# A change to a kernel

A Trainium2 kernel in Tile. Each change is traced through the code before it is run; then its result is given, and at the end why.

## The inputs

From the reference program:

~~~python
D_MODEL = 1024
BATCH = 1
SEQ = 512
DEPTH = 1
CHUNK = 64
GMLP_GROUPS = 8
GMLP_GROUP_DIM = 64
GMLP_WIDTH = GMLP_GROUPS * GMLP_GROUP_DIM
GMLP_BLOCK = 128
DIFF_HEADS = 8
DIFF_QK_DIM = 64
DIFF_V_DIM = 2 * DIFF_QK_DIM
DIFF_QK_WIDTH = DIFF_HEADS * 2 * DIFF_QK_DIM
DIFF_WIDTH = DIFF_HEADS * DIFF_V_DIM
Q_BLOCK = 128
N_GROUPS = 4
EXPERTS_PER_GROUP = 8
N_EXPERTS = N_GROUPS * EXPERTS_PER_GROUP
EXPERT_TOPK = 2
EXPERT_HIDDEN = 512
DISPATCH_BLOCK = 256
ALPHA = (2.0 * DEPTH) ** 0.25
BETA = (8.0 * DEPTH) ** -0.25
LN_EPS = 1e-5
RMS_EPS = 1e-5
OFF_U = 0
OFF_V = OFF_U + GMLP_WIDTH
OFF_Q = OFF_V + GMLP_WIDTH
OFF_K = OFF_Q + DIFF_QK_WIDTH
OFF_VAL = OFF_K + DIFF_QK_WIDTH
OFF_GA = OFF_VAL + DIFF_WIDTH
OFF_GB = OFF_GA + D_MODEL
IN_WIDTH = OFF_GB + D_MODEL
kernel_name = 'hybrid_gmlp_diffattn_hmoe_deepnorm'
~~~

The reference program's inputs, by name, type and shape:

~~~text
x: float32 [1, 512, 1024]
w_in: float32 [1, 1024, 6144]
b_in: float32 [1, 6144]
sg_ln_g: float32 [1, 512]
sg_ln_b: float32 [1, 512]
sg_w: float32 [1, 8, 128, 128]
sg_b: float32 [1, 8, 128]
w_branch_a: float32 [1, 512, 1024]
lam_q1: float32 [1, 64]
lam_k1: float32 [1, 64]
lam_q2: float32 [1, 64]
lam_k2: float32 [1, 64]
subln_g: float32 [1, 128]
w_branch_b: float32 [1, 1024, 1024]
w_out: float32 [1, 1024, 1024]
ln1_g: float32 [1, 1024]
ln1_b: float32 [1, 1024]
w_group: float32 [1, 1024, 4]
b_group: float32 [1, 4]
w_expert: float32 [1, 1024, 32]
b_expert: float32 [1, 32]
w_gate: float32 [1, 32, 1024, 512]
w_up: float32 [1, 32, 1024, 512]
w_down: float32 [1, 32, 512, 1024]
ln2_g: float32 [1, 1024]
ln2_b: float32 [1, 1024]
~~~

## The kernel

This version passes the check below. Parts that the changes do not touch are left out, as marked.

~~~python
import math
from contextlib import ExitStack
import concourse.bass as bass
import concourse.tile as tile
from concourse import mybir
from concourse.bass import ds
from concourse._compat import with_exitstack
F32 = mybir.dt.float32
F32R = mybir.dt.float32r
BF = mybir.dt.bfloat16
F16 = mybir.dt.float16
I32 = mybir.dt.int32
# ... lines 13 to 17 left out
T = 512
D = 1024
NT = 4
HEADS = 8
E = 32
FF = 512
# ... lines 24 to 31 left out
OFF_Q, OFF_K, OFF_VAL, OFF_GA, OFF_GB = 1024, 2048, 3072, 4096, 5120
# ... lines 33 to 35 left out
def hybrid_block(ctx: ExitStack, tc: tile.TileContext, x, w_in, b_in, sg_ln_g, sg_ln_b, sg_w, sg_b,
                 w_branch_a, lam_q1, lam_k1, lam_q2, lam_k2, subln_g, w_branch_b, w_out,
# ... lines 38 to 41 left out
    V, S, G, P = nc.vector, nc.scalar, nc.gpsimd, nc.tensor
    psum = ctx.enter_context(tc.tile_pool(name="psum", bufs=1, space=PS))
    def bank(tag):
        return psum.tile([128, 512], F32, name="ps_" + tag, tag=tag, bufs=4)
# ... lines 46 to 48 left out
    const = ctx.enter_context(tc.tile_pool(name="const", bufs=1, side="left"))
    ident = const.tile([128, 128], F32, name="ident")
    G.memset(ident, 0.0)
    G.affine_select(out=ident, in_=ident, pattern=[[-1, 128]], compare_op=OP.not_equal, fill=1.0,
                    base=0, channel_multiplier=1)
    eps_c = const.tile([128, 1], F32, name="eps_c")
    G.memset(eps_c, EPS)
    def bcast(pool, src, off, n, name, **kw):
        t = pool.tile([128, n], F32, name=name, **kw)
        G.dma_start(t, dram(src, off, [[0, 128], [1, n]]))
        return t
    RS = const.tile([128, NT, E], F32, name="RS")
    O1 = const.tile([128, NT, E], F32, name="O1")
# ... lines 62 to 64 left out
    big = mkpool(ctx, "big", "right")
    def slot(tag, dtype=F32, shape=(128, 4, 512)):
# ... lines 67 to 73 left out
        elif tag[0] == "S":
# ... lines 75 to 78 left out
    def split(src, hi, lo):
        S.copy(hi, src)
        V.tensor_sub(lo, src, hi.bitcast(F32))
    wcount = [0]
    def wunit(parts, nsplit=3):
        return wsplit(wload(parts), nsplit)
    def wload(parts):
        raw = big.tile([128, 2, 512], F32, name="wraw", tag="raw", bufs=2)
        c = 0
        for src, row0, ld, col0, n in parts:
            nc.sync.dma_start(raw[:, :, c:c + n], dram(src, row0 * ld + col0, [[ld, 128], [128 * ld, 2], [1, n]]))
            c += n
        return raw
    def wsplit(raw, nsplit=3):
        w = slot(f"W{wcount[0] % nsplit}", F32R, [128, 2] + list(raw.shape[1:]))
        wcount[0] += 1
        split(raw, w[:, 0], w[:, 1])
        return w[:, 0], w[:, 1]
    def mm3(o, lh, ll, rh, rl, first, last):
        P.matmul(o, lhsT=lh, rhs=rh, start=first, stop=False)
        P.matmul(o, lhsT=lh, rhs=rl, start=False, stop=False)
        P.matmul(o, lhsT=ll, rhs=rh, start=False, stop=last)
    for i in range(2):
        big.tile([128, 2, 512], F32, name="wraw", tag="raw", bufs=2)
    W_ = [slot(f"W{i}", F32R) for i in range(3)]
    X = [slot(f"X{i}", F32R) for i in range(4)]
    O = [slot(f"O{i}") for i in range(4)]
    xT = [(X[d // 2][:, 2 * (d % 2)], X[d // 2][:, 2 * (d % 2) + 1]) for d in range(8)]
    oT = []
# ... lines 108 to 111 left out
    def transpose_x(d, xs):
        pt = bank("w")
        for t in range(NT):
            P.transpose(pt[:, t * 128:(t + 1) * 128], xs[:, t], ident)
        split(pt, *xT[d])
# ... lines 117 to 127 left out
    G.iota(dist, pattern=[[-1, 512]], base=384, channel_multiplier=1, allow_small_or_imprecise_dtypes=True)
    S.activation(dist, dist, AF.Abs)
# ... lines 130 to 137 left out
    bcol = const.tile([128, 49], F32, name="bcol")
    sub8 = const.tile([128, 1], F32, name="sub8")
    def bias_columns():
        pb = bank("w")
        P.transpose(pb[:, :49], brow, ident[:49, :49])
        V.tensor_copy(bcol, pb[:, :49])
        V.tensor_scalar(sub8, bcol[:, 48:49], 1.0 - LAM_INIT, None, op0=OP.mult)
# ... lines 145 to 147 left out
    for i, src in enumerate((lam_q1, lam_k1, lam_q2, lam_k2)):
        G.dma_start(lq[:, i, :], dram(src, 0, [[0, 128], [1, 64]]))
    def lambda_value():
# ... lines 151 to 154 left out
        S.activation(lexp, lsum, AF.Exp)
        V.tensor_scalar(lam, lexp[:, 0:1], lexp[:, 1:2], LAM_INIT, op0=OP.subtract, op1=OP.add)
    unit_list = []
    for u in range(4):
        for k2 in range(4):
            unit_list.append([(w_in, k2 * 256, 6144, OFF_Q + u * 256, 256), (w_in, k2 * 256, 6144, OFF_K + u * 256, 256)])
        unit_list += [u * 8 + k4 for k4 in range(2)]
    for part in (1, 0):
        unit_list += [[(w_in, k2 * 256, 6144, part * 512, 512)] for k2 in range(4)]
    uraw, usplit = {}, {}
    def unit_load(i):
        if i >= len(unit_list) or i in uraw:
            return
        parts = unit_list[i]
        if isinstance(parts, int):
            u, k4 = divmod(parts, 8)
            uraw[i] = big.tile([128, 4, 256], F32, name="wraw", tag="raw", bufs=2)
            nc.sync.dma_start(uraw[i], dram(w_in, k4 * 512 * 6144 + OFF_VAL + u * 256,
                                            [[6144, 128], [128 * 6144, 4], [1, 256]]))
        else:
            uraw[i] = wload(parts)
    steps = []
    def later(n, *fs):
        while len(steps) < n:
            steps.append([])
        steps[n - 1] += fs
    def step():
        if steps:
            for f in steps.pop(0):
                f()
    def unit_hi(i):
        w = slot(f"W{wcount[0] % 3}", F32R, [128, 2] + list(uraw[i].shape[1:]))
        wcount[0] += 1
        S.copy(w[:, 0], uraw[i])
# ... lines 189 to 196 left out
    def project_qk(u):
        acc = [bank("acc") for _ in range(4)]
        xs = {}
        for k2 in range(4):
            i = 6 * u + k2
            if u == 0:
                if k2 == 0:
# ... lines 204 to 211 left out
                if k2 < 2:
                    xs.update({d: load_x(d) for d in range(2 * k2 + 4, 2 * k2 + 6)})
                if k2 < 3:
                    unit_load(k2 + 2)
                    for d in range(2 * k2 + 2, 2 * k2 + 4):
                        transpose_x(d, xs[d])
                if k2 == 2:
                    bias_columns()
            hi, lo = unit(i)
            for c in range(4):
                for kk in range(2):
                    k = 2 * k2 + kk
                    cs = slice(c * 128, (c + 1) * 128)
                    mm3(acc[c], hi[:, kk, cs], lo[:, kk, cs], xT[k][0], xT[k][1], k == 0, k == 7)
                if k2 == 3:
                    take_qk(u, c, acc[c])
                step()
    qk = {}
    def take_qk(u, c, ps):
# ... lines 231 to 235 left out
        hi = qp.tile([128, T], F32R, name="qh" if c < 2 else "kh", bufs=2)
        lo = qp.tile([128, T], F32R, name="ql", bufs=2) if c < 2 else kl
        b = bcol[:, 8 * (1 + c // 2) + h:8 * (1 + c // 2) + h + 1]
        S.activation(hi, ps, AF.Identity, bias=b)
        V.scalar_tensor_tensor(lo, ps, b, hi.bitcast(F32), op0=OP.add, op1=OP.subtract)
        if c < 2:
            moves = ((QS[0:64, 0], hi[0:64]), (QS[64:128, 0], lo[0:64]),
                     (QS[64:128, 1], hi[64:128]), (QS[0:64, 1], lo[64:128]))
        else:
            moves = ((K1[0:64, 0], hi[0:64]), (K1[64:128, 0], hi[0:64]),
                     (K1[0:64, 1], hi[64:128]), (K1[64:128, 1], hi[64:128]))
        for dst, src in moves:
            nc.sync.dma_start(dst.bitcast(F32), src.bitcast(F32))
    def project_v(u):
# ... lines 250 to 252 left out
        raw = [bank("acc") for _ in range(2)]
        for k4 in range(2):
            hi, lo = unit(6 * u + 4 + k4)
            for t in range(NT):
                ts = slice(t * 128, (t + 1) * 128)
                o = raw[t // 2][:, (t % 2) * 256:(t % 2) * 256 + 256]
                for kk in range(4):
                    k = 4 * k4 + kk
                    st = k == 0 and t % 2 == 0
                    P.matmul(o, lhsT=xT[k][0][:, ts], rhs=hi[:, kk], start=st, stop=False, skip_group_check=True)
                    P.matmul(o, lhsT=xT[k][0][:, ts], rhs=lo[:, kk], start=False, stop=False, skip_group_check=True)
                    P.matmul(o, lhsT=xT[k][1][:, ts], rhs=hi[:, kk], start=False, stop=k == 7, skip_group_check=True)
                if k4 == 1 and t % 2:
                    t2 = t // 2
                    vf = qp.tile([128, 2, 256], F32, name="vf", bufs=1)
                    V.tensor_tensor(vf, raw[t2].rearrange("p (t c) -> p t c", t=2),
                                    bv[:, None, :].to_broadcast([128, 2, 256]), op=OP.add)
                    later(1, lambda vf=vf, d=slice(2 * t2, 2 * t2 + 2): split(vf, vh[:, d], vl[:, d]))
# ... lines 271 to 273 left out
    def head_bias(h):
        if h < HEADS:
            biases[h] = ap.tile([128, 512], F32, name="bias", tag="bias")
            G.tensor_scalar(biases[h], dist, -8.0 * 2.0 ** -(h + 1), None, op0=OP.mult)
    o32 = []
    def head_steps(base, h, QS, K1, kl, vh, vl, at_once=False):
# ... lines 280 to 282 left out
        def scores(qt):
            nk = 128 * (qt + 1)
            nm = max(nk, 256)
            qs = slice(qt * 128, (qt + 1) * 128)
            sp = [bank("w"), bank("w")]
            for c in range(2):
                P.matmul(sp[c][:, :nm], lhsT=QS[:, c, qs], rhs=K1[:, c, :nm], start=True, stop=False)
                half = slice(c * 64, c * 64 + 64)
# ... lines 291 to 296 left out
        def exps(qt):
            for c in range(2):
                j = qt * 2 + c
                S.activation(ee[qt][c], ee[qt][c], AF.Exp, bias=small["nmx"][:, j:j + 1], scale=-1.0,
                             accum_out=small["sm"][:, j:j + 1])
        def weights(qt):
            j, ra = slice(qt * 2, qt * 2 + 2), small["ra"]
            V.reciprocal(ra[:, j], small["sm"][:, j])
            V.tensor_scalar(ra[:, qt * 2 + 1:qt * 2 + 2], ra[:, qt * 2 + 1:qt * 2 + 2], lam, -1.0, op0=OP.mult, op1=OP.mult)
        def scale(qt):
            ra = small["ra"]
            S.activation(ee[qt][1], ee[qt][1], AF.Copy, scale=ra[:, qt * 2 + 1:qt * 2 + 2])
# ... lines 309 to 311 left out
        def transposed(g):
            pt = bank("w")
# ... lines 314 to 317 left out
            for i, (qt, kt) in enumerate(blocks):
                P.transpose(pt[:, i * 128:(i + 1) * 128], ee[qt][0][:, kt * 128:(kt + 1) * 128], ident)
# ... lines 320 to 323 left out
        def values():
            small["po"] = po = bank("w")
            vs = slice((h % 2) * 128, (h % 2) * 128 + 128)
            plan = ((0, 0, 0, 512), (1, 1, 0, 384), (2, 2, 256, 256), (3, 2, 0, 256))
            for kt, g, c0, n in plan:
                for i, (l, r) in enumerate(((vh, 0), (vh, 1), (vl, 0))):
                    P.matmul(po[:, 512 - n:], lhsT=l[:, kt, vs], rhs=aT[g][r][:, c0:c0 + n],
                             start=kt == 0 and i == 0, stop=kt == 3 and i == 2)
        def finish_head():
            o32.append(O[2 + h // 4][:, h % 4])
            S.copy(o32[h], small["po"])
# ... lines 335 to 347 left out
        for i, qt in enumerate((3, 2, 1, 0)):
            plan += [(i + n, f(g, qt)) for n, g in ((4, differ), (3, scale), (2, weights), (1, exps))]
        for i, g in enumerate((2, 1, 0)):
# ... lines 351 to 354 left out
    def mean_squares(o32):
        pm = bank("w")
        for r in range(2):
            sq = [ap.tile([128, T], F32, name="sq", tag=tag) for tag in ("e30", "e31", "bias", "sq")]
            for c in range(4):
                S.activation(sq[c], o32[4 * r + c], AF.Square)
# ... lines 361 to 364 left out
    def sublayer_norm(o32, pm):
# ... lines 366 to 379 left out
        S.activation(rinv[:, 0], pm, AF.Sqrt, bias=eps_c)
        V.reciprocal(rinv[:, 0], rinv[:, 0])
        S.copy(rms, rinv[:, 0])
        S.activation(rinv[:, 1], rms.bitcast(F32), AF.Copy, scale=low[:, 0:1])
        V.scalar_tensor_tensor(rms, rinv[:, 0], low[:, 1:2], rinv[:, 1], op0=OP.mult, op1=OP.add)
        on = []
        for h in range(HEADS):
            pb = bank("w")
            P.matmul(pb, lhsT=hsel[:, h], rhs=rms, start=True, stop=True)
            on.append(gp.tile([128, T], F32, name="on", bufs=2))
            V.scalar_tensor_tensor(on[h], o32[h], sub8, pb, op0=OP.mult, op1=OP.mult)
            if h % 2:
                O[h // 2] = slot(f"O{h // 2}", F32R)
                for i in range(2):
                    oT.append((O[h // 2][:, 2 * i], O[h // 2][:, 2 * i + 1]))
                    split(on[h - 1 + i], *oT[-1])
    with tc.manual_schedule():
        head_bias(0)
        for u in range(4):
            project_qk(u)
            if u == 0:
                lambda_value()
            vh, vl = project_v(u)
            if u < 3:
                for j in range(2):
                    head_steps(12 * j, 2 * u + j, *qk.pop(2 * u + j), vh, vl)
            else:
                head_steps(0, 6, *qk.pop(6), vh, vl)
    def project_uv(part, dst, manual):
        if part == 0:
            ms.append(mean_squares(o32))
        acc = [bank("acc") for _ in range(NT)]
        buv = bcast(gp1, b_in, part * 512, 512, "buv")
        for k2 in range(4):
            hi, lo = unit(24 + 4 * (1 - part) + k2)
            for t in range(NT):
                ts = slice(t * 128, (t + 1) * 128)
                for kk in range(2):
                    k = 2 * k2 + kk
                    mm3(acc[t], xT[k][0][:, ts], xT[k][1][:, ts], hi[:, kk], lo[:, kk], k == 0, k == 7)
                step()
        for t in range(NT):
            V.tensor_tensor(dst[:, t], acc[t], buv, op=OP.add)
            S.activation(dst[:, t], dst[:, t], AF.Gelu)
    ms = []
    with tc.manual_schedule():
        project_uv(1, vv, True)
        while steps:
            step()
# ... lines 429 to 435 stand in the diff
    zT = [(Z[f // 2][:, 2 * (f % 2)], Z[f // 2][:, 2 * (f % 2) + 1]) for f in range(4)]
    slot("E0")
    gm = ExitStack()
    gp = mkpool(gm, "gp", "left")
    sublayer_norm(o32, pm)
    if "oT" in dbg:
        for h in range(HEADS):
            nc.sync.dma_start(dbg["oT"][h], oT[h][0].bitcast(F32))
            nc.sync.dma_start(dbg["oTl"][h], oT[h][1].bitcast(F32))
    sgg = bcast(gp, sg_ln_g, 0, 512, "sgg")
    sgb = bcast(gp, sg_ln_b, 0, 512, "sgb")
    bsr = gp.tile([8, 128], F32, name="bsr")
    G.dma_start(bsr, sg_b[0])
    pb = bank("w")
    P.transpose(pb[:, :8], bsr, ident[:8, :8])
    bs = gp.tile([128, 8], F32, name="bs")
    V.tensor_copy(bs, pb[:, :8])
    wsr = gp.tile([128, 8, 128], F32, name="wsr")
    nc.sync.dma_start(wsr, sg_w[0].rearrange("g t s -> t g s"))
    G.memset(wsr[0:64, :, 64:128], 0.0)
    wsT = []
    for g in range(2):
        pt = bank("w")
        for i in range(4):
            P.transpose(pt[:, i * 128:(i + 1) * 128], wsr[:, 4 * g + i, :], ident)
        th = gp.tile([128, 4, 128], F32R, name=f"wsh{g}")
        tl = gp.tile([128, 4, 128], F32R, name=f"wsl{g}")
        split(pt.rearrange("p (a b) -> p a b", a=4), th, tl)
        wsT.append((th, tl))
    vvh = gp.tile([128, NT, 512], F32R, name="vvh")
    vvl = gp.tile([128, NT, 512], F32R, name="vvl")
    def norm_stats(pool, src, nchunk, name):
        st = pool.tile([128, nchunk, 6], F32, name=name + "st", bufs=2)
        for i in range(nchunk):
            V.bn_stats(st[:, i], src[:, i * 512:(i + 1) * 512])
        return norm_finish(pool, st, name)
    def norm_finish(pool, st, name):
        mv = pool.tile([128, 2], F32, name=name + "mv", bufs=2)
        V.bn_aggr(mv, st)
        rstd = pool.tile([128, 1], F32, name=name + "rstd", bufs=2)
        S.activation(rstd, mv[:, 1:2], AF.Sqrt, bias=eps_c)
        V.reciprocal(rstd, rstd)
        return mv[:, 0:1], rstd
    for t in range(NT):
        mean, rstd = norm_stats(gp, vv[:, t], 1, "sg")
# ... lines 481 to 483 left out
    for g in range(8):
        pm = bank("w")
        gs = slice(g * 64, (g + 1) * 64)
        po = pm[:, :256].rearrange("p (n c) -> p n c", n=4)
        mm3(po, wsT[g // 4][0][:, g % 4], wsT[g // 4][1][:, g % 4], vvh[:, :, gs], vvl[:, :, gs], True, True)
        V.scalar_tensor_tensor(vv[:, :, gs], po, bs[:, g:g + 1], uu[:, :, gs], op0=OP.add, op1=OP.mult)
    for f in range(4):
        pt = bank("w")
        for t in range(NT):
            P.transpose(pt[:, t * 128:(t + 1) * 128], vv[:, t, f * 128:(f + 1) * 128], ident)
        split(pt, *zT[f])
    if "zT" in dbg:
        for f in range(4):
            nc.sync.dma_start(dbg["zT"][f], zT[f][0].bitcast(F32))
            nc.sync.dma_start(dbg["zTl"][f], zT[f][1].bitcast(F32))
# ... lines 499 to 504 left out
    S_ = [slot(f"S{i}", F32R) for i in range(4)]
# ... lines 506 to 512 left out
    rp1 = mkpool(p4, "rp1", "left")
    rz = mkpool(p4, "rz", "left")
    def big4(i, name, shape=(128, 2, T)):
        return (rp1 if i else rp0).tile(list(shape), F32, name=name, tag=f"t{i}")
# ... lines 517 to 519 left out
    wb = rq.tile([128, NT, E], F32, name="wb")
    gx = rq.tile([128, NT, 8], F32, name="gx")
    gw = rq.tile([128, 3, NT], F32, name="gw")
    G.memset(LA, -BIG)
    ring = ["E0", "E1", "E2", "O0", "O1", "O2", "O3", "Z0", "Z1", "X0", "X1", "X2", "X3", "S0", "S1"]
    chunks = {}
    NP = E // 2
    order = [(p, c) for p in range(NP - 2) for c in range(12)]
    for cs in ((0, 8), (8, 10), (10, 12)):
        order += [(p, c) for p in (NP - 2, NP - 1) for c in range(*cs)]
    where = {pc: i for i, pc in enumerate(order)}
    def chunk_load(dst, i, kk):
        p, c = order[i]
        if c < 8:
            src = dram((w_gate, w_up)[c // 4], (2 * p * D + 256 * (c % 4) + 128 * kk) * FF,
                       [[FF, 128], [D * FF, 2], [1, FF]])
        elif p < NP - 1 or c < 10:
            src = dram(w_down, (2 * p * FF + 256 * (c % 2) + 128 * kk) * D + 512 * ((c - 8) // 2),
                       [[D, 128], [FF * D, 2], [1, 512]])
        else:
            for j in range(2):
                nc.sync.dma_start(dst[:, j].rearrange("p (k c) -> p k c", k=4),
                                  dram(w_down, (2 * p + j) * FF * D + 512 + 256 * (c - 10) + 128 * kk,
                                       [[D, 128], [128 * D, 4], [1, 128]]))
            return
        nc.sync.dma_start(dst, src)
    held = {}
    def halves(tag):
        if tag not in held:
            if tag == "raw":
                held[tag] = [big.tile([128, 2, 512], F32, name="craw", tag="raw", bufs=2) for _ in range(2)]
            else:
                c = slot(tag, F32, (128, 2, 2, 512))
                held[tag] = [c[:, kk] for kk in range(2)]
        return held[tag]
    def load_chunks(i0, i1):
        for i in range(i0, min(i1, 12 * (E // 2))):
            if i not in chunks:
                chunks[i] = halves(ring[i % len(ring)])
                for kk in range(2):
                    chunk_load(chunks[i][kk], i, kk)
    def chunk(p, r, j, k):
        return chunks[where[p, r + k // 2]][k % 2][:, j]
    stream = [None]
    def load_unit(parts):
        raw = wload(parts)
        if stream[0] is not None:
            if 9 <= stream[0] < 19:
                load_chunks(stream[0] - 6, stream[0] - 5)
            stream[0] += 1
        return raw
    def fm_product(src, ld, col0, kt, rhs, tag, units=()):
        acc = [bank(tag) for _ in range(4)]
        for k2 in range(kt // 2):
            hi, lo = units[k2] if k2 < len(units) else wsplit(load_unit([(src, k2 * 256, ld, col0, 512)]))
            for c in range(4):
                cs = slice(c * 128, (c + 1) * 128)
                for kk in range(2):
                    k = 2 * k2 + kk
                    mm3(acc[c], hi[:, kk, cs], lo[:, kk, cs], rhs[k][0], rhs[k][1], k == 0, k == kt - 1)
        return acc
    desc = const.tile([128, 32], F32, name="desc")
    G.iota(desc, pattern=[[-1, 32]], base=32, channel_multiplier=0, allow_small_or_imprecise_dtypes=True)
    eid = const.tile([128, E], F32, name="eid")
    G.iota(eid, pattern=[[1, E]], base=0, channel_multiplier=0, allow_small_or_imprecise_dtypes=True)
    grp = const.tile([128, E], F32, name="grp")
    G.iota(grp.rearrange("p (g e) -> p g e", g=4), pattern=[[1, 4], [0, 8]], base=0, channel_multiplier=0,
           allow_small_or_imprecise_dtypes=True)
    io1 = const.tile([128, CAP], F32, name="io1")
    G.iota(io1, pattern=[[1, CAP]], base=1, channel_multiplier=0, allow_small_or_imprecise_dtypes=True)
    ones_b = const.tile([128, 128], BF, name="ones_b")
    G.memset(ones_b, 1.0)
    tri = const.tile([128, 128], BF, name="tri")
    G.affine_select(out=tri, in_=ones_b, pattern=[[1, 128]], compare_op=OP.is_gt, fill=0.0, base=0,
                    channel_multiplier=-1)
    sel = const.tile([128, NT, E], BF, name="sel")
    identb = const.tile([128, 128], F16, name="identb")
    V.tensor_copy(identb, ident)
    aux = const.tile([128, NT, E // 2, 8], F16, name="aux")
    for t in range(NT):
        G.memset(aux[:, t, :, 1], float(128 * t))
    G.iota(aux[:, :, :, 0], pattern=[[0, NT], [0, E // 2]], base=1, channel_multiplier=1,
           allow_small_or_imprecise_dtypes=True)
    wr = rz.tile([128, 8, 100], F32, name="wr")
    G.memset(wr, 0.0)
    nc.sync.dma_start(wr[:, :, 32:36], dram(w_group, 0, [[4, 128], [512, 8], [1, 4]]))
    nc.sync.dma_start(wr[:, :, 0:32], dram(w_expert, 0, [[32, 128], [128 * 32, 8], [1, 32]]))
    tmp = big4(2, "tmp")[:, 0]
    gbr, ones_f, br = tmp[0:16, 0:128], tmp[:, 128:256], tmp[:, 256:292]
    G.dma_start(gbr[0:8], dram(ln1_g, 0, [[128, 8], [1, 128]]))
    G.dma_start(gbr[8:16], dram(ln1_b, 0, [[128, 8], [1, 128]]))
    G.dma_start(br[:, 32:36], dram(b_group, 0, [[0, 128], [1, 4]]))
    G.dma_start(br[:, 0:32], dram(b_expert, 0, [[0, 128], [1, 32]]))
    rs_, rc_ = rq.tile([128, 36], F32, name="rs"), rq.tile([128, 36], F32, name="rc")
    gbc = const.tile([128, 3, 8], F32, name="gbc")
    def fold_router():
        pgb = bank("acc")
        P.transpose(pgb[:, :16], gbr, ident[:16, :16])
        V.tensor_copy(gbc[:, 0], pgb[:, 0:8])
        V.tensor_scalar(gbc[:, 1], gbc[:, 0], 1.0 / HSCALE, None, op0=OP.mult)
        V.tensor_copy(gbc[:, 2], pgb[:, 8:16])
        V.tensor_tensor(wr[:, :, 64:100], wr[:, :, 0:36], gbc[:, 2, :, None].to_broadcast([128, 8, 36]), op=OP.mult)
        V.tensor_tensor(wr[:, :, 0:36], wr[:, :, 0:36], gbc[:, 0, :, None].to_broadcast([128, 8, 36]), op=OP.mult)
        G.memset(ones_f, 1.0)
        psc = bank("acc")
        for d in range(8):
            P.matmul(psc[:, :100], lhsT=ones_f, rhs=wr[:, d], start=d == 0, stop=d == 7)
        V.tensor_copy(rs_, psc[:, 0:36])
        V.tensor_add(rc_, psc[:, 64:100], br)
    for n in range(2):
        if n == 1:
            stream[0] = 0
            load_chunks(0, 3)
            for t in range(NT):
                nc.sync.dma_start(h[t], x[0, t * 128:(t + 1) * 128, :])
        part = [big4(c, f"part{c}") for c in range(2)]
        pc = [part[c // 2][:, c % 2] for c in range(4)]
        gate = fm_product(w_in, 6144, OFF_GB + n * 512, 8, xT, "acc", () if n else gate_units)
        for c in range(4):
            S.activation(pc[c], gate[c], AF.Sigmoid, bias=bcol[:, 40 + 4 * n + c:41 + 4 * n + c])
# ... lines 640 to 649 stand in the diff
            S.activation(sg, gate[c], AF.Sigmoid, bias=bcol[:, 32 + 4 * n + c:33 + 4 * n + c])
            V.tensor_mul(sg, sg, prod[c])
            V.tensor_add(pc[c], pc[c], sg)
            split(pc[c], *sT[4 * n + c])
    st1 = [rq.tile([128, 2, 6], F32, name=f"st1{t}") for t in range(NT)]
    warm = const.tile([128, 1], F32, name="warm")
    lgb0 = mv.tile([128, 2, 512], F32, name="lgb0", tag="xh")
    lg = [lgb0[:, 0], mv.tile([128, 512], F32, name="lg1", tag="ohT")]
    lb = [lgb0[:, 1], mv.tile([128, 512], F32, name="lb1", tag="tok1")]
    for n in range(2):
        for v, src in ((lg[n], ln1_g), (lb[n], ln1_b)):
            G.dma_start(v, dram(src, n * 512, [[0, 128], [1, 512]]))
            G.tensor_scalar(v, v, ALPHA, None, op0=OP.mult)
    hT0, hTs = {}, {}
    raws, units = {}, {}
    def w_out_load(v):
        if v < 8:
            raws[v] = load_unit([(w_out, (v % 4) * 256, 1024, (v // 4) * 512, 512)])
    def w_out_split(v):
        if v < 8:
            if v >= 5:
                ring.append(f"W{wcount[0] % 3}")
            if v == 7:
                ring.insert(-2, "raw")
            units[v] = wsplit(raws.pop(v))
    def out_proj(acc, v, t):
        hi, lo = units[v]
        ts = slice(t * 128, (t + 1) * 128)
        for kk in range(2):
            k = 2 * (v % 4) + kk
            mm3(acc[t], sT[k][0][:, ts], sT[k][1][:, ts], hi[:, kk], lo[:, kk], k == 0, k == 7)
    def residual(acc, n, t):
        hn = h[t][:, n * 512:(n + 1) * 512]
        V.scalar_tensor_tensor(hn, hn, ALPHA, acc[t], op0=OP.mult, op1=OP.add)
    def stats(n, t):
        V.bn_stats(st1[t][:, n], h[t][:, n * 512:(n + 1) * 512])
    def transposes(n, t):
        pt = bank("acc")
        for i in range(4):
            P.transpose(pt[:, i * 128:(i + 1) * 128], h[t][:, n * 512 + i * 128:n * 512 + (i + 1) * 128], ident)
        if t % 2 == 0:
            hTs[n, t // 2] = big4(2 if n else 1 - t // 2, "hT", (128, 2, 4, 128))
        hT = hTs[n, t // 2][:, t % 2]
        S.copy(hT, pt.rearrange("p (a b) -> p a b", a=4))
        return hT
    def norm_scalars(pool, st, name):
        mv = pool.tile([128, 2], F32, name=name + "mv", bufs=2)
        V.bn_aggr(mv, st)
        rstd = pool.tile([128, 1], F32, name=name + "rstd", bufs=2)
        S.activation(rstd, mv[:, 1:2], AF.Sqrt, bias=eps_c)
        V.reciprocal(rstd, rstd)
        nb = pool.tile([128, 1], F32, name=name + "nb", bufs=2)
        V.tensor_scalar(nb, mv[:, 0:1], rstd, -1.0, op0=OP.mult, op1=OP.mult)
        return rstd, nb
    def logits_mm(t, hT1):
        pl = bank("acc")
        for d in range(8):
            src = hT0[t] if d < 4 else hT1
            P.matmul(pl[:, :36], lhsT=src[:, d % 4], rhs=wr[:, d, 0:36], start=d == 0, stop=d == 7)
        return pl
    def choose(t, pl, rstd, u):
        L, m8, o1 = LA[:, t], M8[:, t], O1[:, t]
        V.scalar_tensor_tensor(L[:, :36], pl[:, :36], rstd, u, op0=OP.mult, op1=OP.add)
        if "L" in dbg:
            nc.sync.dma_start(dbg["L"][t], L[:, :36])
        i8 = rq.tile([128, 2, 8], U32, name="i8", bufs=2)
        M = rq.tile([128, E], F32, name="M", bufs=2)
        V.max(out=m8[:, 0], in_=L[:, 32:40])
        V.max_index(out=i8[:, 0], in_max=m8[:, 0], in_values=L[:, 32:40])
        V.tensor_scalar(M, grp, i8[:, 0, 0:1], -BIG, op0=OP.not_equal, op1=OP.mult)
        V.tensor_add(M, M, L[:, 0:32])
        V.max(out=m8[:, 1], in_=M)
        V.max_index(out=i8[:, 1], in_max=m8[:, 1], in_values=M)
        V.tensor_scalar(o1, eid, i8[:, 1, 0:1], None, op0=OP.is_equal)
        V.scalar_tensor_tensor(sel[:, t], eid, i8[:, 1, 1:2], o1, op0=OP.is_equal, op1=OP.add)
    def rank_mm(t):
        pr = bank("acc")
# ... lines 727 to 734 left out
    def evacuate(pg, first=False):
        shape = (128, 8, 128)
        xe = big4(0, "xe", shape) if first else mv.tile(list(shape), F32, name="xe", tag="xh")
        for d in range(8):
            src = pg[d // 4][:, (d % 4) * 128:(d % 4 + 1) * 128]
            g, b = gbc[:, 0 if first else 1, d:d + 1], gbc[:, 2, d:d + 1]
            if d < 4:
                S.activation(xe[:, d], src, AF.Identity, bias=b, scale=g)
            else:
                V.tensor_scalar(xe[:, d], src, g, b, op0=OP.mult, op1=OP.add)
        return xe
    def gather0_mm(pg, t):
        for d in range(8):
            P.matmul(pg[d // 4][:, (d % 4) * 128:(d % 4 + 1) * 128], lhsT=h[t][:, d * 128:(d + 1) * 128],
                     rhs=oh0[:, t], start=d % 4 == 0 and t == 0, stop=t == NT - 1,
                     skip_group_check=True)
    def gate_exps():
        V.tensor_tensor(gx[:, :, 0:4], LA[:, :, 32:36], M8[:, :, 0, 0:1].to_broadcast([128, NT, 4]), op=OP.subtract)
        V.tensor_sub(gx[:, :, 4:5], M8[:, :, 1, 1:2], M8[:, :, 1, 0:1])
        S.activation(gx[:, :, 0:5], gx[:, :, 0:5], AF.Exp)
        S.activation(warm, eps_c, AF.Silu)
    def gate_weights():
        gs, w1, w2 = [gw[:, i] for i in range(3)]
        V.tensor_reduce(gs, gx[:, :, 0:4], axis=AX, op=OP.add)
        ex = gx[:, :, 4]
        V.scalar_tensor_tensor(w1, ex, 1.0, gs, op0=OP.add, op1=OP.mult)
        V.reciprocal(w1, w1)
        V.tensor_mul(w2, w1, ex)
        V.tensor_sub(wb, sel, O1)
        V.tensor_mul(wb, wb, w2[:, :, None].to_broadcast([128, NT, E]))
        V.tensor_mul(O1, O1, w1[:, :, None].to_broadcast([128, NT, E]))
        V.tensor_add(Wm, O1, wb)
        flat = lambda v: v.rearrange("p t e -> p (t e)")
        ax = aux.rearrange("p t q j -> p (t q) j")[:, :, 2:8].rearrange("p q (e j) -> p q e j", j=3)
        wv, rv = [flat(v).rearrange("p (q e) -> p q e", e=2) for v in (Wm, wb)]
        V.tensor_scalar(ax[:, :, :, 0], wv, WSCALE, None, op0=OP.mult)
        V.scalar_tensor_tensor(rv, wv, WSCALE, ax[:, :, :, 0], op0=OP.mult, op1=OP.subtract)
        V.tensor_copy(ax[:, :, :, 1], rv)
        V.tensor_sub(ax[:, :, :, 2], rv, ax[:, :, :, 1])
    def norm1(t):
        rstd, nb = norm_scalars(rq, st1[t], "l1")
        u = rq.tile([128, 36], F32, name="u", bufs=2)
        V.scalar_tensor_tensor(u, rs_, nb, rc_, op0=OP.mult, op1=OP.add)
        S.activation(h[t], h[t], AF.Identity, bias=nb, scale=rstd)
        return rstd, u
    for v in range(2):
        w_out_load(v)
    w_out_split(0)
    w_out_load(2)
    w_out_split(1)
    w_out_load(3)
    with tc.manual_schedule():
        S.activation(warm, eps_c, AF.Sqrt)
        acc0 = [bank("acc") for _ in range(NT)]
        for v in range(4):
            w_out_split(v + 2)
            w_out_load(v + 4)
            for t in range(NT):
                out_proj(acc0, v, t)
        acc1 = [bank("w") for _ in range(NT)]
        w_out_split(6)
        for t in range(NT):
            out_proj(acc1, 4, t)
            residual(acc0, 0, t)
            stats(0, t)
        w_out_split(7)
        for t in range(NT):
            out_proj(acc1, 5, t)
            hT0[t] = transposes(0, t)
        load_chunks(13, 17)
        ready, hT1, pl = {}, {}, {}
        def half1(t):
            hT1[t] = transposes(1, t)
            ready[t] = norm1(t)
        def rank_of(t):
            rank(t, rank_mm(t))
        for t in range(NT):
            out_proj(acc1, 6, t)
            if t >= 1:
                half1(t - 1)
            out_proj(acc1, 7, t)
            if t >= 1:
                pl[t - 1] = logits_mm(t - 1, hT1[t - 1])
            residual(acc1, 1, t)
            stats(1, t)
            if t >= 1:
                if t == 2:
                    oh0 = rq.tile([128, NT, CAP * 2], F32, name="oh0")
                if t >= 2:
                    rank_of(t - 2)
                choose(t - 1, pl[t - 1], *ready[t - 1])
        load_chunks(17, 19)
        t = NT - 1
        pg = [bank("w"), bank("w")]
        half1(t)
        gather0_mm(pg, 0)
        pl[t] = logits_mm(t, hT1[t])
        rank_of(t - 1)
        choose(t, pl[t], *ready[t])
        gather0_mm(pg, 1)
        gather0_mm(pg, 2)
        rank_of(t)
        gather0_mm(pg, 3)
        xe = evacuate(pg, True)
        gate_exps()
    def gate_up(p, xe, filler=None):
        pg, pu = bank("acc"), bank("acc")
        for o, base in ((pg, 0), (pu, 4)):
            for k in range(8):
# ... lines 844 to 849 left out
        if p:
            done = where[p, 7] + 1
            load_chunks(done - 8 + AHEAD, done + AHEAD)
        return pg, pu
    with tc.manual_schedule():
        gu = gate_up(0, xe)
        gate_weights()
    ring += ["E4", "E3"]
    AHEAD = len(ring)
# ... lines 859 to 863 left out
    HS = [sTp.tile([128, 4, D], F16, name=f"hs{i}", tag=f"S{2 + i}") for i in range(2)]
# ... lines 865 to 870 left out
    def split_h(t):
        hs[t] = [HS[t // 2][:, 2 * (t % 2) + j] for j in range(2)]
        S.activation(hs[t][0], h[t], AF.Copy, scale=HSCALE)
        V.scalar_tensor_tensor(hs[t][1], h[t], HSCALE, hs[t][0], op0=OP.mult, op1=OP.subtract)
    def scale_h(eng, t, n):
        cs = slice(n * 512, (n + 1) * 512)
        eng.tensor_mul(y[t][:, cs], h[t][:, cs], lg[n])
        eng.tensor_add(y[t][:, cs], y[t][:, cs], lb[n])
# ... lines 879 to 890 left out
    def slot_info(p, ohf, tag="w"):
        pi = bank(tag)
# ... lines 893 to 902 left out
        V.tensor_scalar(ohT, tok1, tid, None, op0=OP.is_equal)
        return ohT
    def glu(pg, pu, scale=1.0 / WSCALE):
        sl = mw.tile([128, FF], F32, name="sl", tag="olo")
        S.activation(sl, pg, AF.Silu)
        V.scalar_tensor_tensor(sl, sl, scale, pu, op0=OP.mult, op1=OP.mult)
        return sl
    def glu_transpose(sl, tag="w", hT=None):
        pt = bank(tag)
        for f in range(4):
            P.transpose(pt[:, f * 128:(f + 1) * 128], sl[:, f * 128:(f + 1) * 128], ident)
        if hT is None:
            hT = mv.tile([128, 4, 128], F32, name="hT", tag="xh")
        S.copy(hT, pt.rearrange("p (a b) -> p a b", a=4))
        return hT
    def down_mm(p, n, hT, ks=range(4), po=None):
        if po is None:
            po = bank("acc")
# ... lines 921 to 926 left out
    def down(p, n, hT, ws):
# ... lines 928 to 930 left out
        S.activation(oh, po, AF.Copy, scale=ws)
        V.scalar_tensor_tensor(ol, po, ws, oh.bitcast(F32), op0=OP.mult, op1=OP.subtract)
        return oh, ol
    def combine(p, n, ohT, oh, ol):
        pcs = [bank("w") for _ in range(NT)]
        for i, o in enumerate((oh, ol)):
# ... lines 937 to 941 left out
    def overflow():
        mx = nc.values_load(cnti[0:1, E:E + 1], min_val=0, max_val=T)
        with tc.If(mx > CAP):
# ... lines 945 to 948 left out
            with tc.For_i(0, E, 1) as e:
                V.tensor_scalar(ecur, ecur, -1.0, None, op0=OP.add)
                ce = nc.values_load(cnti[0:1, ds(e, 1)], min_val=0, max_val=T)
                with tc.If(ce > CAP):
                    for t in range(NT):
# ... lines 954 to 956 left out
                        pgu = [bank("acc"), bank("acc")]
                        for d2 in range(2):
                            hx = mw.tile([128, 4, 128], F32, name="hx", tag="ohi")
                            pt = bank("w")
# ... lines 961 to 969 left out
                            for i in range(4):
                                k = 4 * d2 + i
                                for src, o in ((w_gate, pgu[0]), (w_up, pgu[1])):
                                    for c in range(2):
                                        cs = slice(c * 256, (c + 1) * 256)
                                        w = mw.tile([128, 1, 256], F32, name="ow")
                                        G.dma_start(w, src[0][ds(e, 1), k * 128:(k + 1) * 128, cs]
                                                    .rearrange("o p f -> p o f"))
                                        P.matmul(o[:, cs], lhsT=hx[:, i], rhs=w[:, 0],
                                                 start=k == 0 and c == 0, stop=k == 7, skip_group_check=True)
                        aT = glu_transpose(glu(*pgu, 1.0), hT=mv.tile([128, 4, 128], F32, name="aT", tag="ohT"))
                        for n in range(2):
                            po = bank("acc")
                            for k in range(4):
                                for c in range(2):
                                    cs = slice(n * 512 + c * 256, n * 512 + (c + 1) * 256)
                                    w = mw.tile([128, 1, 256], F32, name="ow")
                                    G.dma_start(w, w_down[0][ds(e, 1), k * 128:(k + 1) * 128, cs]
# ... lines 988 to 994 left out
    def counts():
        pn = bank("w")
# ... lines 997 to 1001 left out
    def ln2_params():
        l2 = halves(ring[12 * (E // 2) % len(ring)])
        for i, src in enumerate((ln2_g, ln2_b)):
            nc.sync.dma_start(l2[i], dram(src, 0, [[0, 128], [512, 2], [1, 512]]))
        return l2
    def y_banks():
        pc = [bank("w") for _ in range(NT)]
        return pc, lambda t: P.matmul(pc[t], lhsT=ident, rhs=y[t][:, 512:], start=True, stop=False,
                                      skip_group_check=True)
    def pair(p, gu, ohf, nxt):
        tid, ws = slot_info(p, ohf)
        sl = glu(*gu)
        pg = [bank("acc"), bank("acc")]
# ... lines 1015 to 1022 left out
        load_chunks(12 * p + 8 + AHEAD, 12 * (p + 1) + AHEAD)
# ... lines 1024 to 1032 left out
    def last_pairs(gu, ohf, nxt):
        pp = (NP - 2, NP - 1)
        l2 = ln2_params()
        spare = [ring[(12 * NP + i) % len(ring)] for i in range(1, 5)]
        for tag in spare:
            held.pop(tag, None)
# ... lines 1039 to 1054 left out
        def split_out(p, n, po, cs):
            oh, ol = [v[:, cs] for v in ov[p, n]]
            S.activation(oh, po[:, cs], AF.Copy, scale=ws[p])
            V.scalar_tensor_tensor(ol, po[:, cs], ws[p], oh.bitcast(F32), op0=OP.mult, op1=OP.subtract)
        pg = [bank("acc"), bank("acc")]
        expand(pp[0], gu, ohf, "w", lambda: gather_mm(pg, nxt, 0, 8))
        xe = evacuate(pg)
        pc, preload = y_banks()
        gu = gate_up(pp[1], xe, preload)
        S.activation(warm2, eps_c, AF.Silu)
        expand(pp[1], gu, nxt, "acc")
        S.activation(warm2, eps_c, AF.Sqrt)
        full = slice(0, 512)
        p0 = {}
        def combine0(ps, ts, ending):
            for t in ts:
                if t not in p0:
                    p0[t] = bank("acc")
            for p in ps:
# ... lines 1074 to 1080 left out
        def combine1(p, cs, stop=False):
            for h in range(2):
                for t in range(NT):
                    P.matmul(pc[t][:, cs], lhsT=ohT[p][:, t * 128:(t + 1) * 128], rhs=ov[p, 1][h][:, cs],
                             start=False, stop=stop and h == 1, skip_group_check=True)
        def columns(po, m):
            p = pp[1]
            cs = slice(m * 128, (m + 1) * 128)
            for k in range(4):
                for j in range(2):
                    P.matmul(po[j * 64:(j + 1) * 64, cs], lhsT=hT[p][:, k, j * 64:(j + 1) * 64],
# ... lines 1092 to 1104 left out
        most, rest = slice(0, 256), slice(256, 512)
        po = [bank("acc"), bank("acc")]
# ... lines 1107 to 1115 left out
        finish(l2, pc)
    def finish(l2, pc):
        mv2 = mw.tile([128, NT, 2], F32, name="mv2")
        sc = mw.tile([128, NT, 2], F32, name="sc")
        z = slot(ring[(12 * NP + 5) % len(ring)])
        diag = slot(ring[(12 * NP + 6) % len(ring)], F32, (128, 16, 128))
        pz = [bank("acc") for _ in range(NT)]
        def shift(t):
            P.matmul(pz[t], lhsT=ident, rhs=l2[1][:, 1], start=True, stop=False, skip_group_check=True)
        def aggregate(t):
            V.bn_aggr(mv2[:, t], st2[t])
            S.activation(sc[:, t, 0:1], mv2[:, t, 1:2], AF.Sqrt, bias=eps_c)
        def scaled(t):
            V.scalar_tensor_tensor(z[:, t], pc[t], mv2[:, t, 0:1], l2[0][:, 1], op0=OP.subtract, op1=OP.mult)
        def offset(t):
            V.tensor_scalar(sc[:, t, 1:2], mv2[:, t, 0:1], sc[:, t, 0:1], -1.0, op0=OP.mult, op1=OP.mult)
        def normal(t):
            yn = y[t][:, 0:512]
            S.activation(yn, yn, AF.Identity, bias=sc[:, t, 1:2], scale=sc[:, t, 0:1])
        def affine(eng, t, cs=slice(0, 512)):
            yn = y[t][:, cs]
            eng.tensor_mul(yn, yn, l2[0][:, 0, cs])
            eng.tensor_add(yn, yn, l2[1][:, 0, cs])
        def first(t):
            yn = y[t][:, 0:512]
            nc.sync.dma_start(out[0, t * 128:(t + 1) * 128, 0:512], yn)
        def second(t):
            P.matmul(pz[t], lhsT=diag[:, t], rhs=z[:, t], start=False, stop=True, skip_group_check=True)
            S.copy(y[t][:, 512:], pz[t])
            nc.sync.dma_start(out[0, t * 128:(t + 1) * 128, 512:], y[t][:, 512:])
        shift(0)
        for t in range(NT):
            V.bn_stats(st2[t][:, 1], pc[t])
# ... lines 1149 to 1157 left out
            S.activation(diag[:, t], ident, AF.Copy, scale=sc[:, t, 0:1])
            if t == 0:
                normal(0)
                affine(G, 0)
                first(0)
# ... lines 1163 to 1166 left out
            if t == 2:
                affine(G, 1)
                first(1)
        a, b = slice(0, 256), slice(256, 512)
# ... lines 1171 to 1176 left out
        first(3)
        first(2)
    with tc.manual_schedule():
        load_chunks(0, AHEAD + 8)
# ... lines 1181 to 1189 left out
        G.iota(tok1, pattern=[[1, T]], base=1, channel_multiplier=0, allow_small_or_imprecise_dtypes=True)
# ... lines 1191 to 1196 left out
    with tc.manual_schedule():
# ... lines 1198 to 1201 left out
_INS = ['x', 'w_in', 'b_in', 'sg_ln_g', 'sg_ln_b', 'sg_w', 'sg_b', 'w_branch_a', 'lam_q1', 'lam_k1', 'lam_q2',
        'lam_k2', 'subln_g', 'w_branch_b', 'w_out', 'ln1_g', 'ln1_b', 'w_group', 'b_group', 'w_expert', 'b_expert',
        'w_gate', 'w_up', 'w_down', 'ln2_g', 'ln2_b']
_OUTS = [((1, 512, 1024), 'float32')]
def kernel(**inputs):
# ... lines 1207 to 1211 left out
    for name in _INS:
        a = _np.ascontiguousarray(inputs[name])
        arrays[f"in_{name}_dram"] = a
        args.append(nc.dram_tensor(f"in_{name}_dram", a.shape, mybir.dt.from_np(a.dtype), kind="ExternalInput").ap())
    for i, (shape, dtype) in enumerate(_OUTS):
        dt = mybir.dt.from_np(_np.dtype(dtype))
        args.append(nc.dram_tensor(f"out_{i}_dram", shape, dt, kind="ExternalOutput").ap())
# ... lines 1219 to 1221 left out
    got = tuple(r.results[0][f"out_{i}_dram"] for i in range(len(_OUTS)))
    return got[0]
~~~

## The check

Each version is built for the chip and then run in the instruction-level simulator with its race detector on. The run must end, and the outputs must be finite and agree with the reference within bounds. A version can fail by a data race, a semaphore race, a deadlock, NaN or inf, wrong values, a read of memory that it has not written, or a refusal by the build. The simulator fills memory that was never written with NaN and refuses most reads of bytes that still belong to an earlier tile. Tile gives a tile its slot at its first write; tiles of one tag take their slots in the order in which the code first writes them, while other ready work may be reordered; a deadlock over slots is found when the kernel is built.

## Change 1, to the kernel above

~~~diff
--- before.py
+++ after.py
@@ -429,7 +429,7 @@
     head_steps(0, 7, *qk.pop(7), vh, vl, True)
     project_uv(0, uu, False)
     pm = ms[0]
-    gate_units = [wunit([(w_in, k2 * 256, 6144, OFF_GB, 512)]) for k2 in range(2)]
+    gate_units = [wunit([(w_in, k2 * 256, 6144, OFF_GB, 512)]) for k2 in range(3)]
     att.close()
     late = mkpool(ctx, "late", "right")
     Z = [slot(f"Z{i}", F32R) for i in range(2)]
@@ -640,10 +640,10 @@
         prod = fm_product(w_branch_b, 1024, n * 512, 8, oT, "w")
         for c in range(4):
             V.tensor_mul(pc[c], pc[c], prod[c])
+        prod = fm_product(w_branch_a, 1024, n * 512, 4, zT, "acc")
+        gate = fm_product(w_in, 6144, OFF_GA + n * 512, 8, xT, "w")
         if n == 0:
             fold_router()
-        prod = fm_product(w_branch_a, 1024, n * 512, 4, zT, "acc")
-        gate = fm_product(w_in, 6144, OFF_GA + n * 512, 8, xT, "w")
         sgt = big4(2, "sg")
         for c in range(4):
             sg = sgt[:, c % 2]
~~~

### Trace

1. The diff has two hunks.
 - Hunk 1: `gate_units` grows from `range(2)` to `range(3)`. It touches tag `raw` (two buffers), tags `W0` to `W2`, `wcount` and the rows of `w_in` at `OFF_GB`.
 - Hunk 2: for n == 0, `fold_router()` moves from before the `w_branch_a` product and `OFF_GA` gate to after them. It touches PSUM tags `acc` and `w`, `tmp` (tag `t2`), `wr`, `gbc`, `rs_`, `rc_`, and the order against `sgt = big4(2, "sg")`.

2. Hunk 1, consumption. `fm_product` takes `units[k2] if k2 < len(units) else wsplit(load_unit(...))`. With kt = 8, k2 runs 0 to 3. Trips 0, 1 and 2 now take the prepared units, and trip 3 loads row 768. Prepared unit 2 loads row 2 * 256 = 512 with column `OFF_GB` and n = 512, exactly what the in-loop load names for n = 0. The values match.

3. Hunk 1, slots. Can three held W units starve anything? Three consecutive `wcount` values take three distinct tags. Trip 3 takes the tag of unit 0, whose matmuls come from trip 0 and wait for nothing later. No printed line between `gate_units` and the gate product calls `wsplit`. Raw tiles go through two buffers and are freed by the split that follows each load. Some lines in between (499-504, 506-512) are left out, so this closes only on the printed ones.

4. Hunk 1, counters. Does the later ring shift? `ring.append(f"W{wcount[0] % 3}")` depends on `wcount`. Formerly 2 + 2 splits fed this gate; now 3 + 1. The total is 4 both times. `stream[0]` is None during n = 0, so no chunk load moves. Closed.

5. Hunk 2, PSUM for n = 0. `bank` gives `bufs=4` per tag. The `OFF_GB` gate takes four `acc` banks, read by the Sigmoid activations. `w_branch_b` takes four `w` banks, read by `V.tensor_mul(pc[c], pc[c], prod[c])`. The `w_branch_a` product then takes all four `acc` banks again, and the `OFF_GA` gate all four `w` banks. Both sets remain live until the loop with `V.tensor_mul(sg, sg, prod[c])`.

6. Now `fold_router()` is written. Its first instruction is `P.transpose(pgb[:, :16], gbr, ident[:16, :16])` with `pgb = bank("acc")`, a fifth `acc` tile. Which release does it need? That of any one of the four `prod` banks: the last reader of `prod[0]` is `V.tensor_mul(sg, sg, prod[0])`, and the other three are last read in the same loop, written after `fold_router`. This block is not inside `tc.manual_schedule()`, so that multiply may be scheduled ahead if it is ready. An `acc` shortage alone therefore need not deadlock. Can the multiply become ready?

7. The multiply reads `sg = sgt[:, c % 2]`, first written by `S.activation(sg, gate[c], AF.Sigmoid, ...)`. `sgt` is `big4(2, "sg")`, tag `t2` in `rp1`. The earlier holder of `t2` is `tmp = big4(2, "tmp")[:, 0]`, of which `gbr`, `ones_f` and `br` are slices. Their readers are all in `fold_router`: the transpose reads `gbr`, the eight matmuls read `ones_f`, and `V.tensor_add(rc_, psc[:, 64:100], br)` reads `br`. So `tmp` releases only after that add.

8. The chain for c = 0: the Sigmoid into `sg` waits for `tmp` to be released; `tmp` waits for `fold_router`'s transpose and final add; the transpose waits for a bank of tag `acc`; that bank waits for the multiply with `prod[0]`; the multiply waits for the Sigmoid. The cycle is closed. `psc` needs a second bank, held by `prod[1]`, so it adds another.

9. Does `t2` have one slot? The buffer count of `mkpool` stands in lines left out. `big4` passes no `bufs`, while tiles of other `mkpool` pools that want two say `bufs=2` (`on` in `gp`, for example), which points to a default of one. With two slots the cycle would open: `sgt` would take the second. The evidence favours one.

10. Could reordering help? The `sgt` write follows the `tmp` writes on one tag, and `tmp` already holds the slot through `G.dma_start(gbr[0:8], ...)`, `br` and the rest. `pgb` follows `prod` on tag `acc`. Putting `pgb` before `prod` would break the order of first writes. No legal order exists. In the old placement `pgb` and `psc` waited only for the `OFF_GB` Sigmoids, written into `part` tiles of `t0` and `t1`, so `tmp` could be released.

11. Remaining places: operands of `fold_router` are unchanged; `rs_`, `rc_` and `gbc` are first read in the later norm and evacuation steps, after either position. No value fault is found.

12. Hunk 1 holds on the printed lines. Hunk 2 makes `fold_router` and the `sg` stage wait on each other through `acc` and `t2`, on any schedule given one `t2` slot. The expected first failure is a slot deadlock found while the kernel is built.

Verdict before the run: it deadlocks (chance of passing: 5 in 100).

### Result

The version deadlocked.

~~~text
DeadlockException: Deadlock detected!
Tile sX0_3709 (needed by I-3710, InstDMACopy from kernel.py::545) is waiting for a slot of tag 'X0' of pool 'big' (bufs=1); all of that tag's slots are held by sX0_82.
Tile sX1_3717 (needed by I-3718, InstDMACopy from kernel.py::545) is waiting for a slot of tag 'X1' of pool 'big' (bufs=1); all of that tag's slots are held by sX1_83.
Tile sX2_3725 (needed by I-3726, InstDMACopy from kernel.py::545) is waiting for a slot of tag 'X2' of pool 'big' (bufs=1); all of that tag's slots are held by sX2_84.
Tile sO0_3503 (needed by I-3504, InstDMACopy from kernel.py::545) is waiting for a slot of tag 'O0' of pool 'big' (bufs=1); all of that tag's slots are held by sO0_2483.
Tile sO1_3539 (needed by I-3540, InstDMACopy from kernel.py::545) is waiting for a slot of tag 'O1' of pool 'big' (bufs=1); all of that tag's slots are held by sO1_2496.
Tile sO2_3571 (needed by I-3572, InstDMACopy from kernel.py::545) is waiting for a slot of tag 'O2' of pool 'big' (bufs=1); all of that tag's slots are held by sO2_2509.
Tile sO3_3603 (needed by I-3604, InstDMACopy from kernel.py::545) is waiting for a slot of tag 'O3' of pool 'big' (bufs=1); all of that tag's slots are held by sO3_2522.
Tile sZ0_3635 (needed by I-3636, InstDMACopy from kernel.py::545) is waiting for a slot of tag 'Z0' of pool 'late' (bufs=1); all of that tag's slots are held by sZ0_2446.
Tile sZ1_3704 (needed by I-3705, InstDMACopy from kernel.py::545) is waiting for a slot of tag 'Z1' of pool 'late' (bufs=1); all of that tag's slots are held by sZ1_2447.
Tile sg_3184 (needed by I-3185, InstActivation from kernel.py::650) is waiting for a slot of tag 't2' of pool 'rp1' (bufs=1); all of that tag's slots are held by tmp_2740.
Tile ps_acc_3165 (needed by I-3166, InstMatmult from kernel.py::617) is waiting for a slot of tag 'acc' of pool 'psum' (bufs=4); all of that tag's slots are held by ps_acc_2983, ps_acc_2984, ps_acc_2985, ps_acc_2986.
[cut]
~~~

## Trying a fix

Step 8 of the trace holds: line 617 is the transpose into `pgb` (`ps_acc_3165`), and `ps_acc_2983` to `ps_acc_2986` are the `w_branch_a` products. Line 650 writes `sg_3184`, which waits for `tmp_2740`; `bufs=1` settles step 9. `fold_router` needs banks freed before `sg`.

~~~diff
--- before.py
+++ after.py
@@ -614,5 +614,5 @@
     gbc = const.tile([128, 3, 8], F32, name="gbc")
     def fold_router():
-        pgb = bank("acc")
+        pgb = bank("w")
         P.transpose(pgb[:, :16], gbr, ident[:16, :16])
         V.tensor_copy(gbc[:, 0], pgb[:, 0:8])
@@ -622,5 +622,5 @@
         V.tensor_tensor(wr[:, :, 0:36], wr[:, :, 0:36], gbc[:, 0, :, None].to_broadcast([128, 8, 36]), op=OP.mult)
         G.memset(ones_f, 1.0)
-        psc = bank("acc")
+        psc = bank("w")
         for d in range(8):
             P.matmul(psc[:, :100], lhsT=ones_f, rhs=wr[:, d], start=d == 0, stop=d == 7)
@@ -642,7 +642,7 @@
             V.tensor_mul(pc[c], pc[c], prod[c])
         prod = fm_product(w_branch_a, 1024, n * 512, 4, zT, "acc")
-        gate = fm_product(w_in, 6144, OFF_GA + n * 512, 8, xT, "w")
         if n == 0:
             fold_router()
+        gate = fm_product(w_in, 6144, OFF_GA + n * 512, 8, xT, "w")
         sgt = big4(2, "sg")
         for c in range(4):
~~~

`fold_router` stays behind the `w_branch_a` product, but its two banks now follow the `w_branch_b` products, which the multiplies into `pc` release without `sg`. Its last add then frees `tmp`. The four `OFF_GA` banks reuse `w` slots in order, and no new memory is taken. The operands stay the same. The remaining risk is the third prepared unit, which the deadlock may have hidden behind unprinted lines; it looks small. Chance of passing: 92 in 100.

The patched version passed the check.

The pass bears out the cycle and the patch, which cures it: `pgb` and `psc` no longer need a bank that waits for `sg`. It gives up half of the move: `fold_router()` stays behind the `w_branch_a` product but again stands before the `OFF_GA` gate. The third entry of `gate_units` stays and was not run without the rest; the patched version was not run on a chip.

## Why change 1 failed

The rule that decides is that a tile keeps its slot until its last accessor, while tiles of one tag are first written in the order of the code. Before the change, the fold's banks came ahead of the `w_branch_a` product, so nothing they waited for needed `sg`. Place and tag go together: behind that product `acc` is full, and behind the `OFF_GA` gate `w` is full as well.

On a chip. The build stops while the instructions are being ordered, so no program exists and nothing reaches a chip.

The trace in hindsight. The forecast was right, and by the true cause. Steps 7 and 8 decided it.

Step 8 is false in one aside: "`psc` needs a second bank, held by `prod[1]`". All readers of `pgb` end before the `psc` matmuls can run, since `wr` is scaled from `gbc`; `psc` can take the bank that `pgb` frees, so one free bank suffices. The cycle stands without it.

Step 9 rested on left-out lines for the slot count, and the message settled it. Step 3's doubt about hunk 1 is settled for the patched version, which keeps the three prepared units and passes.

Step 11 is wrong on `gbc` as written: `fold_router` itself reads it first, in computing `gbc[:, 1]` and then in scaling `wr`; only its readers outside `fold_router` come later. No fault follows from this.

To carry over. When a block that allocates from a tag shared with other tiles is moved later, list which tiles hold that tag at the new place and what their last readers wait for. Include one-slot tags whose old holder has its last accessor inside the moved block.
